# A change to a kernel

A Trainium2 kernel in raw Bass. Each change is traced through the code before it is run; then its result is given, and at the end why.

## The inputs

From the reference program:

~~~python
D_MODEL = 1024
BATCH = 1
SEQ = 256
DEPTH = 1
NSA_WIDTH = D_MODEL // 2
POOL_WIDTH = D_MODEL // 4
SGU_WIDTH = D_MODEL // 4
MIX_WIDTH = NSA_WIDTH + POOL_WIDTH + SGU_WIDTH
NSA_HEADS = 8
NSA_KV_GROUPS = 2
HEADS_PER_GROUP = NSA_HEADS // NSA_KV_GROUPS
HEAD_DIM = NSA_WIDTH // NSA_HEADS
KV_WIDTH = NSA_KV_GROUPS * HEAD_DIM
GATE_WIDTH = NSA_HEADS * 3
CMP_STRIDE = 16
CMP_LEN = 2 * CMP_STRIDE
CMP_HIDDEN = 2 * HEAD_DIM
SEL_BLOCK = 64
SEL_TOPK = 16
N_LOCAL_SEL = 2
SEL_RATIO = SEL_BLOCK // CMP_STRIDE
SEL_AGG = (1.0, 2.0, 2.0, 2.0, 1.0)
FORCE_SCORE = 1e9
WINDOW = 512
Q_BLOCK = 128
REL_BUCKETS = 32
REL_MAX_DIST = 1024
POOL_WINDOWS = (2, 4, 8, 16)
POOL_GROUPS = len(POOL_WINDOWS)
POOL_CH = POOL_WIDTH // POOL_GROUPS
SGU_GROUPS = 4
SGU_CH = SGU_WIDTH // SGU_GROUPS
SGU_CHUNK = 128
IN_WIDTHS = (NSA_WIDTH, KV_WIDTH, KV_WIDTH, KV_WIDTH, KV_WIDTH, KV_WIDTH, KV_WIDTH,
             GATE_WIDTH, POOL_WIDTH, SGU_WIDTH, SGU_WIDTH)
MEM_LEN = 256
def setup_inputs(seed=0):
    out = dict(first_inputs(seed))
    for name, value in second_inputs(seed + 1).items():
        if name != "x":
            out[name + "_2"] = value
    return out
def setup_inputs(seed=0):
    import zlib
    import numpy as np
    out = dict(_drawn_inputs(seed))
    spreads = {}
    factors = {'cmp_b1': 8.0,
     'cmp_b2': 8.0,
     'sgu_norm_b': 8.0,
     'conv_b': 6.794,
     'norm_mix_2': 5.807,
     'gdn_norm_2': 8.0,
     'dsa_q_norm_2': 8.0,
     'dsa_k_norm_2': 8.0,
     'conv_dw_b_2': 8.0,
     'conv_ln_g_2': 64.0,
     'conv_ln_b_2': 43.938,
     'norm_mem_2': 8.0,
     'norm_cross_2': 8.0,
     'xa_q_norm_2': 8.0,
     'xa_k_norm_2': 8.0,
     'norm_mlp_2': 15.185}
    for name, (base, spread) in spreads.items():
        noise = np.random.default_rng([zlib.crc32(name.encode()), seed]).standard_normal(out[name].shape)
        drawn = base * np.exp(spread * noise) if base else spread * noise
        out[name] = __import__('jax').numpy.asarray(drawn.astype(out[name].dtype))
    for name, factor in factors.items():
        out[name] = (out[name] * factor).astype(out[name].dtype)
    return out
~~~

## The kernel

This version passes the check below. Parts that the changes do not touch are left out, as marked.

~~~python
from contextlib import ExitStack
import numpy as np
import concourse.bass as bass
from concourse import mybir
F32 = mybir.dt.float32
F32R = mybir.dt.float32r
ALU = mybir.AluOpType
ACT = mybir.ActivationFunctionType
AX = mybir.AxisListType.X
P = 128
SEQ = 256
TT = SEQ // P
D = 1024
KD = D // P
# ... lines 15 to 27 left out
FFN = ((11 * D // 4) // 128) * 128
FFN_PAIRS = FFN // P
# ... lines 30 to 41 left out
MLP_UNITS = 4 * D // 256
# ... lines 43 to 132 left out
def plan():
    tiles = []
# ... lines 135 to 137 left out
    tiles.extend((n,) for n in ("q0", "q1", "bias_row", "kcvc", "kskw", "vsvw", "gates_parts", "pool", "gates", "u"))
    norm("memkv")
    tiles.extend((("cmp_parts",), ("cmp_h",), ("v",), ("cmp_kv",)))
    for t in range(TT):
        tiles.append(("mk", t))
        tiles.extend(("cmp_s", t, g) for g in range(GROUPS))
    tiles.extend((("pool_out",), ("sgu_out",)))
    tiles.extend(("cmp_pT", t) for t in range(TT))
    tiles.extend(("pT", t, h) for h in range(HEADS) for t in range(TT))
    tiles.append(("mk", 2))
    norm("mem")
    tiles.append(("mk", 3))
    tiles.extend(("mq", c) for c in range(3))
    norm("mem2")
    tiles.extend(("ms", t, 0) for t in range(TT))
    tiles.append(("mq", 3))
    tiles.extend(("mpT", t, 0) for t in range(TT))
    tiles.extend(("ms", t, 1) for t in range(TT))
    tiles.extend(("mo", c) for c in range(2))
    tiles.extend(("mpT", t, 1) for t in range(TT))
    tiles.extend(("mo", c) for c in range(2, 4))
# ... lines 159 to 165 stand in the diff
    tiles.extend((n,) for n in ("ug0", "ug1", "cq", "ck", "ab_parts", "dq", "dqi", "dk", "abw", "ab"))
    tiles.extend((("qkv", 0), ("qkv", 1), ("dr", 0), ("dr", 1), ("ga", 0), ("ga", 1), ("cols",)))
    tiles.extend(("qkv", i) for i in range(2, 6))
    tiles.extend((("row_sum", "all"), ("z", 0), ("br", 0), ("br", 1), ("z", 1)))
    tiles.extend((("kk", 0), ("kk", 1), ("ln_var",), ("qk", 0), ("qk", 1)))
    tiles.extend(("y", 0, t) for t in range(TT))
    for level in range(LEVELS):
        for t in range(TT):
            if level < LEVELS - 1:
                tiles.append(("y", level + 1, t))
            tiles.append(("w", level, t))
    tiles.extend((n, t) for n in ("gu", "gw") for t in range(TT))
    for n in range(NCHUNK):
        if n:
            tiles.append(("ws", n))
        if n < NCHUNK - 1:
            tiles.append(("kv", n))
        tiles.append(("go", n))
        if n == 0:
            tiles.append(("do",))
        elif n == 2:
            tiles.extend(("row_all", "xk", i) for i in range(2))
    tiles.extend((("row_sum", "o"), ("row_all", "o", 0), ("row_all", "o", 1)))
    norm("cross")
    tiles.extend((("xq", 0), ("xq_head", 2), ("xs", 0, 0), ("xs", 1, 0), ("xq", 1)))
# ... lines 191 to 197 stand in the diff
    units += [("up", 0), ("xk", 0), ("xk", 1)]
    for j in range(FFN_PAIRS + DOWN_LAG):
        if 0 < j < FFN_PAIRS:
            units.append(("up", j))
        if j >= DOWN_LAG and j % 2 == 1:
            units.append(("down", (j - DOWN_LAG) // 2))
    units += ["ug0", ("xv", 0), ("xv", 1), "ug1", "cq", "ck", "ab"] + [("qkv", i) for i in range(6)] + [("z", 0), ("z", 1)]
    units += [("out2", i) for i in MIX_ORDER]
    units += [("xq", 0), ("xq", 1), ("xwo", 0), ("xwo", 1)]
    for j in range(MLP_UNITS + MLP_LAG):
        if j < MLP_UNITS:
            units.append(("m1", j))
        if j >= MLP_LAG:
            units.append(("m2", j - MLP_LAG))
# ... lines 212 to 216 left out
    return tiles, units, fills
def block_kernel(nc, a, out):
    ctx = ExitStack()
    with ctx:
        def sb(name, shape):
            return ctx.enter_context(nc.sbuf_tensor(name, shape, F32))
        def sem(name):
            return ctx.enter_context(nc.semaphore(name))
# ... lines 225 to 250 left out
        def cut(at, *shape):
            n = int(np.prod(shape))
            assert at + n <= ARENA
            v = arena[:, at:at + n]
            if len(shape) == 1:
                return v
            names = "abcd"[:len(shape)]
            return v.rearrange(f"p ({' '.join(names)}) -> p {' '.join(names)}", **dict(zip(names, shape)))
# ... lines 259 to 269 left out
        tiles, units, fills = plan()
        TILE = {n: i for i, n in enumerate(tiles)}
        UNIT = {n: i for i, n in enumerate(units)}
        FILL = {n: i for i, n in enumerate(fills)}
        tile_full = sem("tile_full")
# ... lines 275 to 279 left out
        def bank(name):
            return banks[TILE[name] % NB]
        def full(name):
            return tile_full, TILE[name] + 1
        def drained(name):
            return tile_read[TILE[name] % NB], TILE[name] // NB + 1
        def reader(name):
            return tile_read[TILE[name] % NB]
# ... lines 288 to 300 left out
        SPLIT = {u: i for i, u in enumerate(split_units)}
        high_ready = sem("weights_high_ready")
        low_ready = sem("weights_low_ready")
# ... lines 304 to 315 left out
        low_drains.update({("mix", "wo", c): lambda c=c: drained(("mo", c)) for c in range(4)})
        low_drains.update({("mix", "xwo", c): lambda c=c: drained(("xo", c)) for c in range(2)})
# ... lines 318 to 320 left out
        last_down = SPLIT[("down", FFN_PAIRS // 2 - 1)]
        def upto(name):
            return sum(u in SPLIT for u in units[:UNIT[name] + 1]) - 1
        def ffn_ahead(j):
            return 2 if j < 4 else 3
        def before(name):
            return upto(name) - 1 if name in UNIT else -1
        def split_weights(name, *shape):
            names = "abcd"[:len(shape)]
            return slot_of(name).rearrange(
                f"p s ({' '.join(names)}) -> p s {' '.join(names)}", **dict(zip(names, shape)))
# ... lines 332 to 396 left out
        conv_norm = sem("ln_normed")
        conv_mix = sem("conv_mix_ready")
# ... lines 399 to 404 stand in the diff
        toeplitz = cut(1024, HEADS, SEQ)
        pairs = cut(3072, 2, GROUPS, SEQ)
# ... lines 407 to 422 left out
        probs = [[cut(8704 + (2048 if t else 0) + HEAD_ORDER.index(h) * (512 if t else 256), 2, P * (t + 1)) for h in range(HEADS)]
# ... lines 424 to 437 left out
        mprobs = [cut(2048 + 1024 * t, MEM_HEADS, SEQ) for t in range(TT)]
        mprobsT = cut(24576, MEM_HEADS, TT, SEQ)
# ... lines 440 to 445 stand in the diff
        act_s = {"mix": (cut_split(12800, KD, SEQ), cut_split(24576, KD, SEQ)),
                 "memkv": (xn_split[:, :].rearrange("p (k t) -> p k t", k=KD), cut_split(3072, KD, SEQ)),
                 "mix2": (cut_split(24576, KD, SEQ), cut_split(7168, KD, SEQ))}
        act_s.update({stage: (at_rest[:, 0], at_rest[:, 1]) for stage in
                      ("out", "mem", "wo", "ffn", "out2", "cross", "xwo", "mlp")})
        tail_s = cut_split(24576, 2, 2, 2, SEQ)
        def mix_part(product, p, c):
            if product in ("out", "out2") and c >= 2:
                return tail_s[:, p, c - 2]
            return act_s[product][p][:, 2 * c:2 * c + 2, :]
        slot_of_unit, held_before, in_slot = {}, {}, {}
        phases = ((SPLIT_INPUTS, (None, 20480, 8704, None, 20480, None, 20480)), (("mk", "mv"), (None, 20480)),
                  (("out", "mq", "wo", "up", "down"), (None, 20480, 12288, 8192)),
                  (SPLIT_INPUTS_2 + ("qkv", "z"), (20480, None)),
                  (("out2", "xq", "xwo", "m1", "m2"), (None, 12352, 20480, 8192)))
        for kinds, slots in phases:
            phase_units = [u for u in split_units if (u if isinstance(u, str) else u[0]) in kinds]
# ... lines 463 to 516 left out
        xqT = cut(0, XA_HEADS, SEQ)
        xq_sq = cut(1024, XA_HEADS, SEQ)
        xprobs = [cut(2048 + 1024 * t, XA_HEADS, SEQ) for t in range(TT)]
# ... lines 520 to 526 stand in the diff
        root_rows = cut(17984, 2, SEQ)
        ROOTS = {"all": (conc("root_scale"), conc("root_bias"), root_rows[:, 0, :]),
                 "o": (1.0 / P, eps_col(EPS), root_rows[:, 1, :])}
# ... lines 530 to 532 left out
            return stats[:, c:c + 1]
        hT_free = {"mix": None, "memkv": full(("gates_parts",)), "mem": acc_filled(("mv", 3)), "mem2": acc_filled(("out", 3)), "ffn": full(("mk", 3)),
                   "mix2": None, "cross": full(("ab_parts",)), "mlp": full(("xq", 1))}
# ... lines 536 to 549 stand in the diff
            if u in LAST_OF_UNIT:
                continue
            product = u[0]
            if last_unit[product] == u:
                LAST_OF_UNIT[u] = acc_filled((product, 3))
            else:
                spent += 1
                SPENT[u] = spent
                LAST_OF_UNIT[u] = (unit_spent, spent)
# ... lines 559 to 602 left out
        def _(sp):
            def load(u):
                i = UNIT[u]
                if i >= RING:
                    held = units[i - RING]
                    sp.wait_ge(*((low_ready, SPLIT[held] + 1) if held in SPLIT else LAST_OF_UNIT[held]))
# ... lines 609 to 630 left out
        def _(pool):
            chain = [0]
            def link(ins):
                chain[0] += 1
                ins.then_inc(pool_chain, 1)
                pool.wait_ge(pool_chain, chain[0])
# ... lines 637 to 679 left out
            for t in range(TT):
# ... lines 681 to 683 left out
                pool.tensor_tensor(v_n[:, t, :], v_n[:, t, :], parc("sgu_b"), ALU.add).then_inc(sgu_normed, 1)
# ... lines 685 to 747 left out
        def _(act):
            chain = [0]
            def link(ins):
                chain[0] += 1
                ins.then_inc(act_chain, 1)
                act.wait_ge(act_chain, chain[0])
            def square(name, views):
# ... lines 755 to 759 left out
                elif name[0] in ("ffn", "mix2"):
                    spare = xn[:, name[1], :]
                for j, v in enumerate(views):
                    ins = act.activation(spare[:, 0:v.shape[-1]], v, ACT.Square, accum_out=stat(name, j))
                    if j < len(views) - 1:
                        link(ins)
                ins.then_inc(squares, 1)
# ... lines 767 to 772 stand in the diff
                    i = split_done[0]
                    u = split_units[i]
                    act.wait_ge(*loaded(u))
                    if held_before[u] is not None:
                        act.wait_ge(*LAST_OF_UNIT[held_before[u]])
                    act.activation(slot_of(u)[:, 0, :], weights(u, 2048), ACT.Copy).then_inc(high_ready, 1)
                    split_done[0] += 1
            def high_rows(stage):
                for t in range(TT):
                    for half in range(2):
                        act.wait_ge(*drained(("normT", stage, t, half)))
                        act.activation(act_s[stage][0][:, 4 * half:4 * half + 4, P * t:P * t + P],
                                       norm_target.get(stage, hT)[:, 4 * half:4 * half + 4, P * t:P * t + P], ACT.Copy
# ... lines 786 to 792 left out
            def halves(name):
                return bank(name)[:, :].rearrange("p (c t) -> p c t", c=2)
            for i in range(2):
                name = (f"q{i}",)
                drain(name, qT[:, 2 * i:2 * i + 2, :], halves(name), scale=DK ** -0.5).then_inc(reader(name), 1)
                high_parts(upto("kskw") + i)
            drain(("kcvc",), kcvcT, halves(("kcvc",))).then_inc(reader(("kcvc",)), 1)
# ... lines 800 to 807 left out
            drain(("kskw",), keysT, halves(("kskw",))).then_inc(reader(("kskw",)), 1)
            high_parts(upto("u"))
            drain(("vsvw",), values.rearrange("p j t d -> p t j d"),
                  bank(("vsvw",))[:, :].rearrange("p (t j d) -> p t j d", t=TT, j=2)).then_inc(reader(("vsvw",)), 1)
            drain(("gates_parts",), gate_parts, bank(("gates_parts",))[:, 0:SEQ]).then_inc(reader(("gates_parts",)), 1)
            high_parts(upto("v"))
            drain(("gates",), gates.rearrange("p t h b -> p t (h b)"),
# ... lines 815 to 818 left out
            drain(("pool",), pool_a[:, :, 16:272], halves(("pool",))).then_inc(reader(("pool",)), 1)
            drain(("u",), uT, halves(("u",)), ACT.Gelu_apprx_tanh).then_inc(reader(("u",)), 1)
            high_parts(upto(("mk", 0)))
            drain(("cmp_parts",), cmp_parts, bank(("cmp_parts",))[:, 0:2 * P].rearrange("p (v d) -> p v d", v=2)
# ... lines 823 to 830 left out
            drain(("v",), v_g, halves(("v",)), ACT.Gelu_apprx_tanh).then_inc(reader(("v",)), 1)
# ... lines 832 to 841 left out
            for t in range(TT):
                head_exps(t, 0, HEADS // 2)
                high_parts(upto(("mv", 0)) + t)
                drain(("mk", t), kmT[:, 2 * t:2 * t + 2, :], halves(("mk", t))).then_inc(reader(("mk", t)), 1)
# ... lines 846 to 849 left out
            for t in range(TT):
                for half in range(2):
                    f = ("mv", 2 * t + half)
                    act.wait_ge(*acc_filled(f))
                    act.activation(vm[:, t, 512 * half:512 * half + 512], acc(f)[:, :], ACT.Copy).then_inc(acc_read, 1)
            def high_mix(product, c, src, ready=None):
                if ready is not None:
                    act.wait_ge(*ready)
                act.activation(mix_part(product, 0, c), src, ACT.Copy).then_inc(acts_high, 1)
# ... lines 859 to 877 left out
            def drain_keys(c):
                drain(("mk", c), kmT[:, 2 * c:2 * c + 2, :], halves(("mk", c))).then_inc(reader(("mk", c)), 1)
# ... lines 880 to 885 left out
            def drain_queries(c):
                drain(("mq", c), qmT[:, 2 * c:2 * c + 2, :], halves(("mq", c)), scale=MEM_DIM ** -0.5).then_inc(reader(("mq", c)), 1)
            for c in range(3):
# ... lines 889 to 896 left out
                elif c == 1:
                    high_parts(upto(("wo", 0)))
                    for t in range(TT):
                        act.wait_ge(rstd_ready, STATI[("mem2", t)] + 1)
                        act.activation(xn[:, t, :], xn[:, t, :], ACT.Copy, scale=stat(("mem2", t))).then_inc(normed, 1)
# ... lines 902 to 912 left out
            for c in range(4):
                high_mix("wo", c, halves(("mo", c)), full(("mo", c)))
            high_parts(upto(("up", 1)))
            post_squares("wo", "wo_post")
            next_squares("ffn", 2)
            def drain_cross_keys(c):
                drain(("xk", c), xkT[:, 2 * c:2 * c + 2, :], halves(("xk", c))).then_inc(reader(("xk", c)), 1)
            drain_cross_keys(0)
            high_rows("ffn")
            drain_cross_keys(1)
# ... lines 923 to 948 stand in the diff
            def drain_cross_values(t):
                drain(("cross_v", t), xv[:, t, :], bank(("cross_v", t))[:, :]).then_inc(reader(("cross_v", t)), 1)
# ... lines 951 to 955 left out
            drain(("ug1",), gate_s, halves(("ug1",)), ACT.Sigmoid).then_inc(reader(("ug1",)), 1)
            high_parts(upto("ck"))
            drain(("cq",), cqT, halves(("cq",))).then_inc(reader(("cq",)), 1)
            high_parts(upto(("qkv", 0)))
            drain(("ck",), ckvT, bank(("ck",))[:, 0:SEQ])
            act.activation(kidxT, bank(("ck",))[:, SEQ:512], ACT.Copy).then_inc(reader(("ck",)), 1)
            high_parts(upto(("qkv", 1)))
            drain(("ab_parts",), ab_parts, bank(("ab_parts",))[:, 0:SEQ]).then_inc(reader(("ab_parts",)), 1)
            drain(("dq",), dqT, halves(("dq",))).then_inc(reader(("dq",)), 1)
            drain(("dqi",), dqiT, halves(("dqi",))).then_inc(reader(("dqi",)), 1)
            drain(("dk",), dkT, bank(("dk",))[:, 0:SEQ])
            act.activation(dv, bank(("dk",))[:, SEQ:SEQ + P].rearrange("p (t d) -> p t d", t=TT), ACT.Copy
                           ).then_inc(reader(("dk",)), 1)
            name = ("abw",)
            drain(name, w_idx, bank(name)[:, 0:8].rearrange("p (t n) -> p t n", t=TT), ACT.Copy, scale=1.0 / 16
                  ).then_inc(reader(name), 1)
            act.wait_ge(rows_cleared, 1)
            drain(("ab",), row_tmp[0:4, 0, :], bank(("ab",))[0:4, 0:SEQ], ACT.Identity, bias=parc("dt_bias")[0:4, :])
# ... lines 974 to 1008 left out
            def row_root(tag):
                scale, bias, roots = ROOTS[tag]
                name = ("row_sum", tag)
                drain(name, roots, bank(name)[:, 0:SEQ], ACT.Sqrt, scale=scale, bias=bias).then_inc(reader(name), 1)
            for i in range(1, 6):
# ... lines 1014 to 1020 left out
                if i == 1:
                    for n in range(2):
                        drain(("dr", n), exp_decay[:, 2 * n:2 * n + 2, :], halves(("dr", n)), ACT.Exp
                              ).then_inc(reader(("dr", n)), 1)
                    for t in range(TT):
                        drain(("ga", t), gamma[t], bank(("ga", t))[:, 0:SEQ].rearrange("p (h i) -> p h i", h=GDN_HEADS),
# ... lines 1027 to 1034 left out
            drain(("z", 0), zT[:, 0:2, :], halves(("z", 0)), ACT.Silu).then_inc(reader(("z", 0)), 1)
            act.wait_ge(*acc_drained(("ln_mean", 0)))
            act.activation(conv_sq, conv_y, ACT.Square).then_inc(conv_sq_ready, 1)
            drain(("z", 1), zT[:, 2:4, :], halves(("z", 1)), ACT.Silu).then_inc(reader(("z", 1)), 1)
            high_parts(upto(("out2", MIX_ORDER[0])))
            name = ("ln_var",)
            drain(name, conv_sq[:, 0, :], bank(name)[:, 0:SEQ], ACT.Sqrt, scale=1.0 / SEQ, bias=eps_col(EPS)
                  ).then_inc(reader(name), 1)
            def inverse_steps(level):
                for t in range(TT):
# ... lines 1045 to 1047 left out
                    drain(name, pair_of[t], bank(name)[:, :].rearrange("p (h w i) -> p h w i", h=GDN_HEADS, w=2)
# ... lines 1049 to 1076 left out
            for t in range(TT):
                drain(("gu", t), u_n[t], bank(("gu", t))[:, :].rearrange("p (h d) -> p h d", h=GDN_HEADS)
                      ).then_inc(reader(("gu", t)), 1)
            for t in range(TT):
                drain(("gw", t), wT[t], bank(("gw", t))[:, :].rearrange("p (h d) -> p h d", h=GDN_HEADS)
# ... lines 1082 to 1087 left out
            for n in range(NCHUNK):
                name = ("go", n)
                drain(name, oT[:, :, CHUNK * n:CHUNK * n + CHUNK],
                      bank(name)[:, 0:4 * CHUNK].rearrange("p (h i) -> p h i", h=GDN_HEADS)).then_inc(reader(name), 1)
                if n == 0:
                    drain(("do",), mixT[:, 4:6, :], halves(("do",))).then_inc(reader(("do",)), 1)
# ... lines 1094 to 1115 left out
            def cross_queries(h, n, name, at):
                src = bank(name)[:, at:at + SEQ * n].rearrange("p (c t) -> p c t", c=n)
                drain(name, xq_sq[:, h:h + n, :], src, ACT.Square).then_inc(xq_squares, 1)
                act.activation(xqT[:, h:h + n, :], src, ACT.Copy, scale=parc("xq_norm")).then_inc(reader(name), 1)
            def cross_exps(hp):
                for t in range(TT):
                    if hp == 1 and t == 1:
                        high_mix("xwo", 0, halves(("xo", 0)), full(("xo", 0)))
# ... lines 1124 to 1135 left out
            high_parts(upto(("m1", 0)))
            high_mix("xwo", 1, halves(("xo", 1)), full(("xo", 1)))
            high_parts(upto(("m1", 1)))
            squares_of_sum("xwo", "mlp")
            high_rows("mlp")
# ... lines 1141 to 1153 stand in the diff
        def _(dve):
            chain = [0]
            def link(ins):
                chain[0] += 1
                ins.then_inc(dve_chain, 1)
                dve.wait_ge(dve_chain, chain[0])
# ... lines 1160 to 1163 left out
            def low_rows(stage, t, half):
                high, low = act_s[stage]
                at = slice(4 * half, 4 * half + 4), slice(P * t, P * t + P)
                dve.wait_ge(*high_there(("rows", stage, t, half)))
                dve.tensor_tensor(low[:, *at], norm_target.get(stage, hT)[:, *at], high[:, *at], ALU.subtract
                                  ).then_inc(acts_low, 1)
            def norm_by_token_tile(stage):
# ... lines 1171 to 1180 left out
                        dve.tensor_tensor(to[:, 4 * half:4 * half + 4, P * t:P * t + P],
                                          bank(name)[:, :].rearrange("p (k t) -> p k t", k=4), g,
                                          ALU.mult).then_inc(reader(name), 1)
# ... lines 1184 to 1189 stand in the diff
                    dve.wait_ge(*free)
                pieces = [(t, half) for t in range(TT) for half in range(2)]
                for t, half in pieces:
# ... lines 1193 to 1202 left out
            def low_parts(last):
                while split_done[0] < min(last + 1, len(split_units)):
                    i = split_done[0]
                    dve.wait_ge(high_ready, i + 1)
                    slot = slot_of(split_units[i])
                    dve.tensor_tensor(slot[:, 1, :], weights(split_units[i], 2048), slot[:, 0, :], ALU.subtract
                                      ).then_inc(low_ready, 1)
                    split_done[0] += 1
# ... lines 1211 to 1251 left out
            def compressed_scores(t):
                for g in range(GROUPS):
# ... lines 1254 to 1256 left out
                    dve.tensor_tensor(cmp_p[:, t, hs, 0:NCMP],
                                      bank(name)[:, 0:HG * NCMP].rearrange("p (h c) -> p h c", h=HG),
                                      cmp_bias[:, t, hs, :], ALU.add).then_inc(reader(name), 1)
# ... lines 1260 to 1263 left out
                dve.tensor_tensor(cmp_p[:, t, :, 0:NCMP], cmp_p[:, t, :, 0:NCMP],
                                  soft[:, t, 0, :, 0:1].broadcast_to([P, HEADS, NCMP]), ALU.add).then_inc(neg_max, 1)
# ... lines 1266 to 1349 left out
            def post_norm(product, stage, n_gain):
                dve.wait_ge(gain_in, 16 * n_gain)
                for t in range(TT):
# ... lines 1353 to 1359 left out
                    dve.tensor_tensor(x[:, t, :], x[:, t, :], xn[:, t, :], ALU.add).then_inc(x_done, 1)
# ... lines 1361 to 1403 left out
                memory_lows(c)
            low_parts(upto(("up", 1)))
# ... lines 1406 to 1422 stand in the diff
                    dve.wait_ge(unit_spent, SPENT[("down", (j - 4) // 2)])
                dve.tensor_tensor(prod_s[j % 4][:, 0, :], act_g[j % 2], conv[j % 3][:, 1, :], ALU.mult)
                link(dve.tensor_tensor(prod[j % 2], act_g[j % 2], conv[j % 3][:, 1, :], ALU.mult))
                dve.tensor_tensor(prod_s[j % 4][:, 1, :], prod[j % 2], prod_s[j % 4][:, 0, :], ALU.subtract
                                  ).then_inc(gated, 1)
# ... lines 1428 to 1437 stand in the diff
            low_parts(upto("ug1"))
            link(dve.memset(y_pad[:, :, 0:CONV_TAPS - 1], 0.0))
# ... lines 1440 to 1447 left out
            def conv_taps(first, end):
                y = conv_y[:, 0, :]
                for w in range(first, min(end, CONV_TAPS)):
                    src = y_pad[:, 0, w:w + SEQ]
                    if w == 0:
                        ins = dve.tensor_scalar(y, src, dw[:, 0, 0:1], parc("dw_b")[:, 0:1], ALU.mult, ALU.add)
                    else:
                        ins = dve.scalar_tensor_tensor(out=y, in0=src, scalar=dw[:, 0, w:w + 1], in1=y, op0=ALU.mult,
                                                       op1=ALU.add)
# ... lines 1457 to 1663 left out
            for n in range(NCHUNK):
# ... lines 1665 to 1669 left out
                else:
# ... lines 1671 to 1673 left out
                    dve.scalar_tensor_tensor(out=v_new[r, :, :], in0=heads(name)[r, :, :], scalar=-1.0, in1=u_n[t][r, :, :],
                                             op0=ALU.mult, op1=ALU.add).then_inc(reader(name), 1)
# ... lines 1676 to 1709 left out
            def add_product(product):
                for t in range(TT):
                    for half in range(2):
# ... lines 1713 to 1715 left out
                        dve.tensor_tensor(x[:, t, c], acc(f)[:, :], x[:, t, c], ALU.add).then_inc(acc_read, 1)
# ... lines 1717 to 1720 left out
            def cross_means(hp):
                dve.wait_ge(*acc_filled(("xq_sums", hp)))
                dve.tensor_scalar(xq_root[:, hp], acc(("xq_sums", hp))[:, 0:4].rearrange("p (t j) -> p t j", t=TT),
                                  P * EPS, None, ALU.add).then_inc(acc_read, 1)
            def cross_maxima(hp):
                for t in range(TT):
                    name = ("xs", t, hp)
                    dve.wait_ge(*full(name))
                    high = xsoft[:, hp, 0, t]
# ... lines 1730 to 1732 left out
                    dve.tensor_tensor(high, high, xq_root[:, hp, t], ALU.mult).then_inc(x_max, 1)
# ... lines 1734 to 1759 left out
            low_parts(upto(("m1", 0)))
            cross_lows(1)
            low_parts(upto(("m1", 1)))
            add_product("xwo")
            scale_rows("mlp", lambda t: x[:, t, :])
            drain_norm("mlp")
# ... lines 1766 to 1773 stand in the diff
            low_parts(len(split_units) - 1)
            add_product("m2")
        @block.tensor
        def _(pe):
            def open_tile(name):
                i = TILE[name]
                if i >= NB:
                    pe.wait_ge(tile_read[i % NB], i // NB)
                return banks[i % NB]
# ... lines 1783 to 1805 left out
            def column_parts(name, unit):
                ps = open_tile(name)
                pe.wait_ge(*loaded(unit))
# ... lines 1809 to 1815 left out
            def pair_by_token_tile(name, unit, stage):
                ps = open_tile(name)
                pe.wait_ge(*loaded(unit))
# ... lines 1819 to 1855 left out
            def split_pair(name, stage, unit=None, between=None):
                ps = open_tile(name)
                unit = name if unit is None else unit
                pe.wait_ge(low_ready, SPLIT[unit] + 1)
                w = split_weights(unit, KD, 256)
                for c in range(2):
                    for k in range(KD):
                        if between is not None:
                            between(KD * c + k)
# ... lines 1865 to 1870 stand in the diff
                for k in range(KD):
                    ins = split_matmul(ps[:, 0:SEQ], lambda p: w[:, p, k, P * c:P * c + P],
                                       lambda p: act_s[stage][p][:, k, :], k == 0, k == KD - 1)
                ins.then_inc(tile_full, 1)
            def split_steps(unit, first, last, lhs, steps):
                w = split_weights(unit, 2, D)
                for kk, t, half in steps:
                    ins = split_matmul(acc((unit[0], 2 * t + half))[:, :], lambda p: lhs(p, kk, t),
# ... lines 1879 to 1882 left out
            def split_tall(name, unit, stage, between=None):
                ps = open_tile(name)
                pe.wait_ge(low_ready, SPLIT[unit] + 1)
                w = split_weights(unit, KD, 256)
# ... lines 1887 to 1893 left out
            def split_product_unit(unit, first, last, lhs):
                pe.wait_ge(low_ready, SPLIT[unit] + 1)
# ... lines 1896 to 1906 left out
            def split_last_units(unit_names, first, lhs, ready=None):
                for t in range(TT):
                    for n, unit in enumerate(unit_names):
                        if t == 0:
                            if ready is not None:
                                pe.wait_ge(*ready(n))
                            pe.wait_ge(low_ready, SPLIT[unit] + 1)
# ... lines 1914 to 2104 left out
            for t in range(TT):
                pe.wait_ge(acc_read, FILL[("out", 2 * t + 1)] - 3)
                for n, c in enumerate(early):
                    if t == 0:
                        pe.wait_ge(*low_there(("mix", "out", c)))
                        pe.wait_ge(low_ready, SPLIT[("out", c)] + 1)
# ... lines 2111 to 2180 left out
            split_last_units([("wo", c) for c in (2, 3)], False,
                             lambda n, p, kk, t: act_s["wo"][p][:, 2 * (2 + n) + kk, P * t:P * t + P],
# ... lines 2183 to 2185 left out
            norm_T_and_keys("ffn", 8, ("xk", 1), mixT)
            open_product("down")
            for j in range(FFN_PAIRS + DOWN_LAG):
# ... lines 2189 to 2195 stand in the diff
                    if i == FFN_PAIRS // 2 - 1:
                        split_last_units([("down", i)], False,
                                         lambda n, p, kk, t: prod_s[(2 * i + kk) % 4][:, p, P * t:P * t + P])
# ... lines 2199 to 2208 left out
            split_pair(("ug0",), "mix2", "ug0")
            split_pair(("ug1",), "mix2", "ug1")
            split_pair(("cq",), "mix2", "cq")
            split_pair(("ck",), "mix2", "ck")
# ... lines 2213 to 2390 left out
            def out2_part(steps):
                for n, kk, t, half in out2_steps[:steps]:
                    c = MIX_ORDER[n]
                    if (kk, t, half) == (0, 0, 0):
# ... lines 2395 to 2397 left out
                        pe.wait_ge(low_ready, SPLIT[("out2", c)] + 1)
# ... lines 2399 to 2540 left out
            pe.wait_ge(low_ready, SPLIT[("xq", 1)] + 1)
# ... lines 2542 to 2559 left out
            def xwo_steps(c, steps):
                return split_steps(("xwo", c), c == 0, c == 1,
                                   lambda p, kk, t: act_s["xwo"][p][:, 2 * c + kk, P * t:P * t + P], steps)
# ... lines 2563 to 2566 left out
            pe.wait_ge(low_ready, SPLIT[("xwo", 0)] + 1)
# ... lines 2568 to 2573 left out
            pe.wait_ge(low_ready, SPLIT[("xwo", 1)] + 1)
            for t in range(TT):
                xwo_steps(1, rows_of(t))
            norm_T("mlp", 14)
            open_product("m2")
            for j in range(MLP_UNITS):
                if j == 0:
# ... lines 2581 to 2587 stand in the diff
                    split_product_unit(("m2", i), i == 0, False,
                                       lambda p, kk, t: relu2_s[i % 3][:, p, kk, P * t:P * t + P])
            last_two = (MLP_UNITS - 2, MLP_UNITS - 1)
            split_last_units([("m2", i) for i in last_two], False,
                             lambda n, p, kk, t: relu2_s[last_two[n] % 3][:, p, kk, P * t:P * t + P],
                             lambda n: (relu_sq, last_two[n] + 1))
def pack(n, spec, parts):
    c = np.zeros((P, n), np.float32)
    for name, v in parts.items():
# ... lines 2597 to 2672 left out
~~~

## The check

Each version is built for the chip and then run in the instruction-level simulator with its race detector on. The run must end, and the outputs must be finite and agree with the reference within bounds. A version can fail by a data race, a semaphore race, a deadlock, NaN or inf, wrong values, a read of memory that it has not written, or a refusal by the build. The simulator fills memory that was never written with NaN and refuses most reads of bytes that still belong to an earlier tile.

## Change 1, to the kernel above

~~~diff
--- before.py
+++ after.py
@@ -159,7 +159,7 @@
     tiles.append(("xk", 0))
     norm("ffn")
     tiles.append(("xk", 1))
-    tiles.extend(("up", j) for j in range(FFN_PAIRS))
+    tiles.extend(("up", j, c) for j in range(FFN_PAIRS) for c in range(2))
     tiles.append(("cross_v", 0))
     norm("mix2")
     tiles.append(("cross_v", 1))
@@ -191,7 +191,8 @@
     tiles.extend((("xpT", 0, 0), ("xpT", 1, 0), ("xs", 0, 1), ("xs", 1, 1)))
     tiles.extend((("xo", 0), ("xpT", 0, 1), ("xpT", 1, 1), ("xo", 1)))
     norm("mlp")
-    tiles.extend(("m1", j) for j in range(MLP_UNITS))
+    tiles.append(("m1", 0))
+    tiles.extend(("m1", j, c) for j in range(1, MLP_UNITS) for c in range(2))
     units = ["q0", "q1", "kcvc", "kskw", "vsvw", "gates", "pool", "u", "v", "cmp_w1k", "cmp_w1v"]
     units += [("mk", 0), ("mk", 1)] + [("mv", c) for c in range(4)] + [("out", c) for c in MIX_ORDER]
     units += [("mq", 0), ("mk", 2), ("mk", 3)] + [("mq", c) for c in range(1, 4)] + [("wo", c) for c in range(4)]
@@ -399,6 +400,10 @@
         x_max = sem("cross_neg_max")
         x_weighed = sem("cross_probs_weighed")
         relu_sq = sem("mlp_squared")
+        relu_full = sem("mlp_square_full")
+        conv_tapped = sem("ffn_conv_tapped")
+        side_copied = sem("second_sides_copied")
+        SIDES = [name for name in tiles if name[0] in ("up", "m1") and len(name) == 3]
         relu_high = sem("mlp_square_high")
         mix_tail = sem("mix_tail_ready")
         qT = cut(0, 4, SEQ)
@@ -440,6 +445,8 @@
         msoft = small[:, 0:TT * 3 * MEM_HEADS].rearrange("p (t k h) -> p t k h", t=TT, k=3)
         conv = [cut(512 * i, 2, SEQ) for i in range(3)]
         act_g = [cut(1536 + 256 * i, SEQ) for i in range(2)]
+        side = [cut(3072 + 256 * i, SEQ) for i in range(4)]
+        up_sum = [cut(18432 + 512 * i, 2, SEQ) for i in range(2)]
         prod = [cut(2048 + 256 * i, SEQ) for i in range(2)]
         prod_s = [cut_split(16384 + 512 * i, 2, SEQ) for i in range(4)]
         at_rest = cut_split(4096, 2, KD, SEQ)
@@ -520,7 +527,7 @@
         xprobsT = cut(16448, XA_HEADS, TT, SEQ)
         xsoft = cut(18496, 2, 2, TT, 2)
         xq_root = cut(18512, 2, TT, 2)
-        relu_h = [cut(512 * i, 2, SEQ) for i in range(2)]
+        m1_sum = [cut(512 * i, 2, SEQ) for i in range(2)]
         relu2 = [cut(1024 + 512 * i, 2, SEQ) for i in range(2)]
         relu2_s = [cut_split(16448 + 1024 * i, 2, 2, SEQ) for i in range(3)]
         xk_sq = mixT[:, 0:4, :]
@@ -536,14 +543,15 @@
         LAST_OF_UNIT = {u: full((u,)) for u in ("q0", "q1", "kcvc", "kskw", "vsvw", "pool", "u", "v")}
         LAST_OF_UNIT["gates"] = full(("gates_parts",))
         LAST_OF_UNIT.update({"cmp_w1k": full(("cmp_parts",)), "cmp_w1v": full(("cmp_parts",))})
-        LAST_OF_UNIT.update({u: full(u) for u in units if u in TILE})
+        LAST_TILE = {u: u if u in TILE else (*u, 1) for u in units if u in TILE or isinstance(u, tuple) and (*u, 1) in TILE}
+        LAST_OF_UNIT.update({u: full(name) for u, name in LAST_TILE.items()})
         LAST_OF_UNIT.update({("xv", c): full(("cross_v", 1)) for c in range(2)})
         LAST_OF_UNIT.update({u: full((u,)) for u in ("cq", "ck", "ug0", "ug1")})
         LAST_OF_UNIT["ab"] = full(("ab_parts",))
         spent = 0
         last_unit = {}
         for u in units:
-            if isinstance(u, tuple) and u not in TILE:
+            if isinstance(u, tuple) and u not in LAST_TILE:
                 last_unit[u[0]] = u
         SPENT = {}
         for u in units:
@@ -767,6 +775,8 @@
             def drain(name, dst, src, func=ACT.Copy, **kw):
                 act.wait_ge(*full(name))
                 return act.activation(dst, src, func, **kw)
+            def copy_side(name):
+                drain(name, side[SIDES.index(name) % 4], bank(name)[:, SEQ:512]).then_inc(side_copied, 1)
             split_done = [0]
             def high_parts(last):
                 while split_done[0] < min(last + 1, len(split_units)):
@@ -923,26 +933,28 @@
             cw = parc("conv_w").rearrange("p (j g w) -> p j g w", g=2, w=3)
             cb = parc("conv_b").rearrange("p (j g) -> p j g", g=2)
             def last_tap(j):
-                name = ("up", j)
-                act.wait_ge(*full(name))
                 if j >= 3:
                     act.wait_ge(gated, j - 2)
                 for g in range(2):
-                    ins = act.activation(conv[j % 3][:, g, :], bank(name)[:, SEQ * g:SEQ * g + SEQ], ACT.Identity,
+                    act.wait_ge(*drained(("up", j, g)))
+                    ins = act.activation(conv[j % 3][:, g, :], up_sum[j % 2][:, g, :], ACT.Identity,
                                          scale=cw[:, j, g, 2:3], bias=cb[:, j, g:g + 1])
                 ins.then_inc(tap2, 1)
             def gate_gelu(j):
-                act.wait_ge(*drained(("up", j)))
+                act.wait_ge(conv_tapped, j + 1)
                 if j >= 2:
                     act.wait_ge(gated, j - 1)
                 act.activation(act_g[j % 2], conv[j % 3][:, 0, :], ACT.Gelu_apprx_tanh).then_inc(gate_act, 1)
             for j in range(FFN_PAIRS + 1):
                 if j < FFN_PAIRS:
                     high_parts(min(upto(("up", j)) + ffn_ahead(j), last_down))
+                    copy_side(("up", j, 0))
+                if j >= 1:
+                    gate_gelu(j - 1)
+                if j < FFN_PAIRS:
+                    copy_side(("up", j, 1))
                     last_tap(j)
                     high_parts(min(before(("up", j + 1)) + ffn_ahead(j + 1), last_down))
-                if j >= 1:
-                    gate_gelu(j - 1)
             high_parts(upto("ug0"))
             post_squares("down", "down_post")
             next_squares("mix2", 4)
@@ -1141,13 +1153,13 @@
             high_parts(upto(("m1", 2)))
             for j in range(MLP_UNITS):
                 high_parts(upto(("m1", j)) + 3)
-                if j >= 2:
-                    act.wait_ge(relu_sq, j - 1)
-                drain(("m1", j), relu_h[j % 2], halves(("m1", j)), ACT.Relu).then_inc(reader(("m1", j)), 1)
-                act.wait_ge(*drained(("m1", j)))
+                if j:
+                    for c in range(2):
+                        copy_side(("m1", j, c))
+                act.wait_ge(relu_full, j + 1)
                 if j >= 3:
                     act.wait_ge(unit_spent, SPENT[("m2", j - 3)])
-                act.activation(relu2_s[j % 3][:, 0], relu_h[j % 2], ACT.Square).then_inc(relu_high, 1)
+                act.activation(relu2_s[j % 3][:, 0], relu2[j % 2], ACT.Copy).then_inc(relu_high, 1)
                 high_parts(before(("m1", j + 1)) + 3)
             high_parts(len(split_units) - 1)
         @block.vector
@@ -1184,6 +1196,9 @@
                 for t in range(TT):
                     for half in range(2):
                         low_rows(stage, t, half)
+            def both_sides(name, out):
+                dve.wait_ge(side_copied, SIDES.index(name) + 1)
+                dve.tensor_tensor(out, bank(name)[:, 0:SEQ], side[SIDES.index(name) % 4], ALU.add).then_inc(reader(name), 1)
             def drain_norm(stage):
                 free, to = hT_free[stage], norm_target.get(stage, hT)
                 if free is not None:
@@ -1406,17 +1421,18 @@
             post_norm("wo", "wo_post", 2)
             norm_by_token_tile("ffn")
             cw = parc("conv_w").rearrange("p (j g w) -> p j g w", g=2, w=3)
+            def sums(j, g):
+                both_sides(("up", j, g), up_sum[j % 2][:, g, :])
             def taps(j):
-                name = ("up", j)
                 dve.wait_ge(tap2, j + 1)
                 for s in (1, 2):
                     for g in range(2):
                         c = conv[j % 3][:, g, s:SEQ]
-                        ins = dve.scalar_tensor_tensor(out=c, in0=bank(name)[:, SEQ * g:SEQ * g + SEQ - s],
+                        ins = dve.scalar_tensor_tensor(out=c, in0=up_sum[j % 2][:, g, 0:SEQ - s],
                                                        scalar=cw[:, j, g, 2 - s:3 - s], in1=c, op0=ALU.mult, op1=ALU.add)
                     if s == 1:
                         link(ins)
-                ins.then_inc(reader(name), 1)
+                ins.then_inc(conv_tapped, 1)
             def gate_times_value(j):
                 dve.wait_ge(gate_act, j + 1)
                 if j >= 4:
@@ -1428,10 +1444,13 @@
             for j in range(FFN_PAIRS + 1):
                 if j < FFN_PAIRS:
                     low_parts(min(upto(("up", j)) + ffn_ahead(j), last_down))
-                    taps(j)
-                    low_parts(min(before(("up", j + 1)) + ffn_ahead(j + 1), last_down))
+                    sums(j, 0)
                 if j >= 1:
                     gate_times_value(j - 1)
+                if j < FFN_PAIRS:
+                    sums(j, 1)
+                    low_parts(min(before(("up", j + 1)) + ffn_ahead(j + 1), last_down))
+                    taps(j)
             low_parts(upto("ug0"))
             post_norm("down", "down_post", 3)
             norm_by_token_tile("mix2")
@@ -1766,8 +1785,17 @@
             low_parts(upto(("m1", 2)))
             for j in range(MLP_UNITS):
                 low_parts(upto(("m1", j)) + 3)
-                dve.wait_ge(*drained(("m1", j)))
-                link(dve.tensor_tensor(relu2[j % 2], relu_h[j % 2], relu_h[j % 2], ALU.mult))
+                if j == 0:
+                    dve.wait_ge(*full(("m1", 0)))
+                    link(dve.tensor_copy(m1_sum[0], bank(("m1", 0))[:, :].rearrange("p (c t) -> p c t", c=2)))
+                else:
+                    for c in range(2):
+                        both_sides(("m1", j, c), m1_sum[j % 2][:, c, :])
+                    dve.wait_ge(*drained(("m1", j, 1)))
+                    dve.wait_ge(*drained(("m1", j, 0)))
+                ins = dve.scalar_tensor_tensor(out=relu2[j % 2], in0=m1_sum[j % 2], scalar=0.0, in1=m1_sum[j % 2], op0=ALU.max,
+                                               op1=ALU.mult)
+                ins.then_inc(relu_full, 1)
                 dve.wait_ge(relu_high, j + 1)
                 dve.tensor_tensor(relu2_s[j % 3][:, 1], relu2[j % 2], relu2_s[j % 3][:, 0], ALU.subtract).then_inc(relu_sq, 1)
                 low_parts(before(("m1", j + 1)) + 3)
@@ -1865,6 +1893,20 @@
                         ins = split_matmul(ps[:, SEQ * c:SEQ * c + SEQ], lambda p: w[:, p, k, P * c:P * c + P],
                                            lambda p: act_s[stage][p][:, k, :], k == 0, k == KD - 1)
                 ins.then_inc(tile_full, 1)
+            def split_pair_sides(unit, stage):
+                pe.wait_ge(low_ready, SPLIT[unit] + 1)
+                w = split_weights(unit, KD, 256)
+                for c in range(2):
+                    ps = open_tile((*unit, c))
+                    for k in range(KD):
+                        high, low = (w[:, p, k, P * c:P * c + P] for p in range(2))
+                        if k == KD - 1:
+                            pe.matmul(ps[:, 0:SEQ], low, act_s[stage][0][:, k, :], start=False, stop=False)
+                        ins = pe.matmul(ps[:, :].rearrange("p (s t) -> p s t", s=2), high, at_rest[:, :, k, :],
+                                        start=(k == 0), stop=(k == KD - 1))
+                        if k < KD - 1:
+                            pe.matmul(ps[:, 0:SEQ], low, act_s[stage][0][:, k, :], start=False, stop=False)
+                    ins.then_inc(tile_full, 1)
             def split_chunk(name, unit, stage, c):
                 ps = open_tile(name)
                 w = split_weights(unit, KD, 256)
@@ -2189,7 +2231,7 @@
                 if j == 0:
                     rows_split("ffn")
                 if j < FFN_PAIRS:
-                    split_pair(("up", j), "ffn")
+                    split_pair_sides(("up", j), "ffn")
                 if j >= DOWN_LAG and j % 2 == 1:
                     i = (j - DOWN_LAG) // 2
                     pe.wait_ge(gated, 2 * i + 2)
@@ -2581,7 +2623,7 @@
                     pair_by_token_tile(("m1", 0), ("m1", 0), "mlp")
                     rows_split("mlp")
                 elif j < MLP_UNITS:
-                    split_pair(("m1", j), "mlp")
+                    split_pair_sides(("m1", j), "mlp")
                 if MLP_LAG <= j < MLP_UNITS:
                     i = j - MLP_LAG
                     pe.wait_ge(relu_sq, i + 1)
~~~

### Trace

**Step 1, the hunks in order.**
- `plan()`: each `("up", j)` tile becomes `("up", j, 0)` and `("up", j, 1)`. Each `("m1", j)` with j >= 1 splits likewise, while `("m1", 0)` stays whole.
- Semaphores: new `relu_full`, `conv_tapped`, `side_copied`, and the list `SIDES`.
- Arena: `side` 3072 to 4096, `up_sum` 18432 to 19456. `relu_h` is renamed `m1_sum`, at 0 to 1024.
- `LAST_TILE` maps a unit to its last tile, and `last_unit` uses it.
- ACT: `copy_side`, a changed `last_tap` and `gate_gelu`, a reordered ffn loop, a changed m1 loop.
- DVE: `both_sides`, `sums`, changed `taps`, a reordered ffn loop, a changed m1 loop.
- PE: `split_pair_sides` replaces `split_pair` for up and m1 (j >= 1).

**Step 2, LAST_TILE.** Could `(*u, 1) in TILE` catch a unit of another kind? Three-element tile names printed start with cmp_s, pT, ms, mpT, y, w, row_all, xs, xpT, up, m1. None of the unit kinds mv, out, wo, down, out2, xwo, m2 is among them. `("m1", 0)` maps to itself, `("m1", 3)` to `("m1", 3, 1)`. Unit completion is therefore the c = 1 tile, the last to read the slot's weights.

**Step 3, the matmul sums.** `at_rest[:, :, k, :]` is [128, 2, 256], high then low activations, 512 columns into one bank of 512 fp32. For k = 0 the high weights open with `start=True` over the whole bank, then `low` adds into `ps[:, 0:SEQ]`. At k = 7 the low matmul comes first and the 512-wide one stops. Columns 0:256 get wh·xh + wl·xh, columns 256:512 get wh·xl. The Trainium skill's PSUM page says `first_mm` clears the bits of the whole bank; only one clears here, before every add, so nothing is lost. Adding the two halves gives the three-term split product. Stages "ffn" and "mlp" both have `act_s` equal to the two parts of `at_rest`, so the direct use of `at_rest` matches.

**Step 4, copying the side.** ACT waits `full(name)`, reads `bank(name)[:, SEQ:512]`, increments `side_copied`. DVE waits `side_copied` >= index + 1, then reads columns 0:SEQ. Is there a bank collision between ACT and DVE? The DVE read waits for the completion of the ACT read of that tile, and PE reopens only after `reader(name)`. The operands of the add are one PSUM and one SBUF, which is legal.
Is `side[s % 4]` rewritten too early? At ffn, `last_tap(j - 1)` on ACT already waited `drained` for both tiles of j-1, and hence for every side up to 2j-1. `copy_side(("up", j, 0))` comes after that. In the m1 loop, ACT waits `relu_full >= j`, after trip j-1's `both_sides`. Both loops close.

**Step 5, up_sum and the taps.** DVE writes `up_sum[j % 2][:, g]`; ACT waits `drained(("up", j, g))`, reads it, writes conv, increments `tap2`. DVE `taps(j)` waits `tap2 >= j + 1`, which implies its own sums landed. This satisfies the same-engine read-after-write warning of the VectorE page in the Trainium skill. For j = 2, sums overwrite buffer 0: ACT's read in `last_tap(0)` preceded `tap2 = 1`, awaited in `taps(0)`; DVE's own reads are earlier in its queue, and gate trip 2's `gate_times_value(1)` lies further on. The gate act for 1 waits `conv_tapped >= 2`, and `taps(0)` ended before the link inside `taps(1)`, so buffer 0 is free.

**Step 6, does the ffn order lock?** Trip 0: ACT copies (0,0), (0,1); DVE sums both; ACT taps, `tap2 = 1`; ACT high parts; DVE low parts, then taps, `conv_tapped = 1`. Trip 1: ACT `gate_gelu(0)` needs `conv_tapped` 1, supplied; DVE sums (1,0), then needs `gate_act` 1, supplied before ACT's copy of (1,1). Trip 5: `gate_times_value(4)` needs `("down", 0)` spent; that unit needs only early `gated` counts. DVE's moved `low_parts(before(...))` needs ACT's `high_parts` after `last_tap(j)`, which needs `sums(j, 1)`, already issued. Last trip 22 runs only the gelu and the product of 21. No cycle appears; `DOWN_LAG` and the slot code are left out.

**Step 7, conv reuse.** `last_tap(j)` waits `gated >= j - 2`, so the product of j-3 has read `conv[j % 3]`. `gate_gelu` waits `conv_tapped`, incremented by the last tap instruction. The data order is the old one under a new semaphore.

**Step 8, arena overlap.** `prod_s` ends at 18432 and `up_sum` starts there; `side` ends at 4096, where `at_rest` starts. In the mlp, `relu2` ends at 2048, and `side` covers old `xprobs[1]`, which is finished before the mlp rows. Some other cuts over these columns are left out.

**Step 9, the m1 loop, j = 0.** ACT's removed `drain(("m1", j), ...).then_inc(reader(("m1", j)), 1)` was the release of the tile. Who releases `("m1", 0)` now? DVE waits `full(("m1", 0))`, then runs `link(dve.tensor_copy(m1_sum[0], bank(("m1", 0))...))`. `link` does `ins.then_inc(dve_chain, 1)` and a wait on it. The next instruction increments `relu_full`, and the last `relu_sq`. ACT in trip 0 skips `copy_side`, waits `relu_full`, increments `relu_high`. Both loops are printed whole, and neither increments `tile_read` for this bank.

**Step 10, follow the missing increment.** Let T be `TILE[("m1", 0)]`. Every tile i satisfies `open_tile` with `tile_read[i % NB] >= i // NB`, one increment per earlier tile of the bank. Tile T + NB waits for T // NB + 1, but the count stays at T // NB. NB is in left-out lines; with four accumulators in eight banks, it would be 4, and T + 4 is `("m1", 2, 1)`. The m1 tiles number 1 + 2 · 15 = 31, so for any NB up to 8 a successor in that bank exists.
PE stops in `open_tile(("m1", 2, 1))`. ACT waits `full(("m1", 2, 1))` in `copy_side`, DVE waits the matching `side_copied`. Nobody else increments this bank's `tile_read`.

**Step 11, the rest of m1.** For j >= 1, DVE waits both `drained` before reading `m1_sum`. `relu2[j % 2]` is rewritten only after `relu_high` j-1. max(x, 0)·x equals relu squared. None of this supplies the missing count.

**Step 12, weighing.** The ffn part holds on the printed lines. The m1 loop loses the release of `("m1", 0)`, a hang on every schedule, in the third or a nearby m1 unit. An unseen arena overlap could be met earlier but has no printed evidence. The forecast is a deadlock.

Verdict before the run: it deadlocks (chance of passing: 3 in 100).

### Result

The version deadlocked.

~~~text
DeadlockException: Deadlock detected!
simulate(): machine quiescent with 40 timeline(s) still parked — deadlock:
  core 0 I-1657: parked on SemWait { wait: SyncWait { sync_type: semaphore, id: 100, ant_name: Some("tile_full"), wait_mode: sem_ge_imm, wait_value: Some(231), wait_reg: None }, receive_overhead_ns: 8 }
  core 0 I-253: parked on SemWait { wait: SyncWait { sync_type: semaphore, id: 112, ant_name: Some("weights_low_ready"), wait_mode: sem_ge_imm, wait_value: Some(83), wait_reg: None }, receive_overhead_ns: 0 }
  core 0 I-3230: parked on SemWait { wait: SyncWait { sync_type: semaphore, id: 187, ant_name: Some("second_sides_copied"), wait_mode: sem_ge_imm, wait_value: Some(48), wait_reg: None }, receive_overhead_ns: 7 }
  core 0 I-7747: parked on SemWait { wait: SyncWait { sync_type: semaphore, id: 103, ant_name: Some("tile_read2"), wait_mode: sem_ge_imm, wait_value: Some(57), wait_reg: None }, receive_overhead_ns: 29 }
[cut]
~~~

## Trying a fix

Steps 9 and 10 found this. The message stops at `tile_full` 231, `tile_read2` 57 and `second_sides_copied` 48, which fit `("m1", 2, 1)`: tile 230, 230 // 4 = 57, side 47. The DVE copy must release `("m1", 0)`, after its PSUM read.

~~~diff
--- before.py
+++ after.py
@@ -1788,5 +1788,7 @@
                 if j == 0:
                     dve.wait_ge(*full(("m1", 0)))
-                    link(dve.tensor_copy(m1_sum[0], bank(("m1", 0))[:, :].rearrange("p (c t) -> p c t", c=2)))
+                    dve.tensor_copy(m1_sum[0], bank(("m1", 0))[:, :].rearrange("p (c t) -> p c t", c=2)
+                                    ).then_inc(reader(("m1", 0)), 1)
+                    dve.wait_ge(*drained(("m1", 0)))
                 else:
                     for c in range(2):
~~~

The copy now supplies the missing increment, so tile 230 can open. The wait on `drained(("m1", 0))` replaces the one in `link` and still holds the squaring back until `m1_sum[0]` has landed. Later releases of this bank come after that wait on DVE, so the count stays ordered. The remaining risk is a fault in the later m1 trips that the hang hid, such as an overlap in the arena; the printed buffer waits there close. Chance of passing: 90 in 100.

The patched version passed the check.

The run confirms that the release of `("m1", 0)` was the missing count and that nothing later in the m1 loop fails the check; the patched version was not run on a chip. The patch cures the fault. Its wait stands where the one in `link` stood, so it gives up no overlap and no part of the change. The divisor 4 stands in left-out lines; the message bears it out.

## Why change 1 failed

A tile whose bank is opened again owes one increment to that bank's `tile_read`, after its last read. The rule comes from `open_tile`, which waits for `i // NB`, one for each earlier tile of the bank. Before the change, ACT's `drain(("m1", j), ...).then_inc(reader(("m1", j)), 1)` paid it; `link` adds only to `dve_chain`.

A chip would be harmed too (not run): the Trainium skill's page on debugging hangs lists unsatisfiable semaphore waits as a cause of hangs.

The trace in hindsight. The forecast was right. Steps 9 and 10 decided it, by the real cause.

Step 9 says "neither increments `tile_read` for this bank". That is too wide: `both_sides(("m1", 2, 1), ...)` would increment that semaphore, but it stands behind the stall. The missing increment is that of `("m1", 0)` alone.

Step 10 guessed NB = 4 from left-out lines. The message bears out that value and the stalled tile. The count of 31 m1 tiles holds.

Step 8 rested on left-out cuts. The patched version keeps the same ffn and arena code and passes, so those doubts close for the checker.

To carry over. When a change moves the reading of a PSUM tile to another engine or splits one tile of a family, check that every tile, the special first one included, still gets its one increment on the semaphore by which the bank is reopened. A chain semaphore on the same read does not replace it.
